# A change to a kernel

A Trainium2 kernel in Tile. Each change is traced through the code before it is run; then its result is given, and at the end why.

## The inputs

From the reference program:

~~~python
D_MODEL = 2048
BATCH = 1
SEQ = 256
DEPTH = 1
DEC_BATCH = 8
DEC_SEQ = 8
PAST_LEN = 1024
PAGE_SIZE = 128
D_CONV = D_MODEL // 2
CONV_WIDTH = 3
HEAD_DIM = 64
N_HEADS = (D_MODEL // 2) // HEAD_DIM
N_KV_HEADS = N_HEADS // 4
GROUP = N_HEADS // N_KV_HEADS
D_ATTN = N_HEADS * HEAD_DIM
D_KV = N_KV_HEADS * HEAD_DIM
WINDOW = 128
NUM_BUCKETS = 32
MAX_DISTANCE = 128
D_FF = -(-8 * D_MODEL // (3 * 256)) * 256
EPS = 1e-6
SPLIT_SIZES = (D_CONV, D_CONV, D_CONV, D_ATTN, D_KV, D_KV, D_MODEL, D_MODEL)
D_IN_PROJ = 3 * D_CONV + D_ATTN + 2 * D_KV + 2 * D_MODEL
kernel_name = 'hybrid_shortconv_swa_sink_decoder_step'
_drawn_inputs = setup_inputs
def setup_inputs(seed: int = 0) -> dict:
    key = jax.random.key(seed)
    ks = jax.random.split(key, 20)
    f32 = jnp.float32
    wc = min(WINDOW, PAST_LEN)
    def nrm(k, shape, scale):
        return jax.random.normal(k, shape, f32) * scale
    return {
        'x_prompt': nrm(ks[0], (BATCH, SEQ, D_MODEL), 1.0),
        'x_sample': nrm(ks[1], (DEC_BATCH, DEC_SEQ, D_MODEL), 1.0),
        'cache_k': nrm(ks[2], (DEPTH, DEC_BATCH, wc, N_KV_HEADS, HEAD_DIM), 1.0),
        'cache_v': nrm(ks[3], (DEPTH, DEC_BATCH, wc, N_KV_HEADS, HEAD_DIM), 1.0),
        'state_conv': nrm(ks[4], (DEPTH, DEC_BATCH, CONV_WIDTH - 1, D_CONV), 1.0),
        'rel_bias': nrm(ks[5], (NUM_BUCKETS, N_HEADS), 0.5),
        'w_in': nrm(ks[6], (DEPTH, D_MODEL, D_IN_PROJ), D_MODEL ** -0.5),
        'w_conv': nrm(ks[7], (DEPTH, CONV_WIDTH, D_CONV), CONV_WIDTH ** -0.5),
        'w_conv_out': nrm(ks[8], (DEPTH, D_CONV, D_MODEL), D_CONV ** -0.5),
        'sinks': nrm(ks[9], (DEPTH, N_HEADS), 0.5),
        'w_attn_out': nrm(ks[10], (DEPTH, D_ATTN, D_MODEL), D_ATTN ** -0.5),
        'w_o': nrm(ks[11], (DEPTH, D_MODEL, D_MODEL), D_MODEL ** -0.5),
        'g_mix': 1.0 + nrm(ks[12], (DEPTH, D_MODEL), 0.02),
        'g_ffn': 1.0 + nrm(ks[13], (DEPTH, D_MODEL), 0.02),
        'w_gate': nrm(ks[14], (DEPTH, D_MODEL, D_FF), D_MODEL ** -0.5),
        'w_up': nrm(ks[15], (DEPTH, D_MODEL, D_FF), D_MODEL ** -0.5),
        'w_down': nrm(ks[16], (DEPTH, D_FF, D_MODEL), D_FF ** -0.5),
        'g_final': 1.0 + nrm(ks[17], (D_MODEL,), 0.02),
    }
def setup_inputs(seed=0):
    import zlib
    import numpy as np
    out = dict(_drawn_inputs(seed))
    spreads = {}
    factors = {'sinks': 8.0, 'g_ffn': 4.149, 'g_final': 2.825}
    for name, (base, spread) in spreads.items():
        noise = np.random.default_rng([zlib.crc32(name.encode()), seed]).standard_normal(out[name].shape)
        drawn = base * np.exp(spread * noise) if base else spread * noise
        out[name] = __import__('jax').numpy.asarray(drawn.astype(out[name].dtype))
    for name, factor in factors.items():
        out[name] = (out[name] * factor).astype(out[name].dtype)
    return out
~~~

## The kernel

This version passes the check below. Parts that the changes do not touch are left out, as marked.

~~~python
import math
from contextlib import ExitStack
import concourse.bass as bass
import concourse.tile as tile
from concourse import mybir
from concourse._compat import with_exitstack
F32 = mybir.dt.float32
F32R = mybir.dt.float32r
AF = mybir.ActivationFunctionType
ALU = mybir.AluOpType
AX = mybir.AxisListType
PSUM = bass.MemoryType.PSUM
D = 2048
TP, NB, TS = 256, 8, 8
T = TP + NB * TS
DC = 1024
NH, NKV, HD, GRP = 16, 4, 64, 4
DKV = NKV * HD
WIN = 128
NBK = 32
FF = 5632
EPS = 1e-6
NEG = -1.0e30
P = 128
KC = D // P
CW = 256
KT = 4
O_B, O_C, O_H, O_Q = 0, DC, 2 * DC, 3 * DC
O_GC = O_Q + NH * HD
O_GA = O_GC + D
EL = 384
VX = 16 + KC * T
LAG = 3
VW = 16
E0 = D - 512
TR = T - P
NS = 5
JS = T // NS
NP = 8
JT = T // NP
JR = P // NP
JM = 2 * JT - JR
XB = [1] * 4 + [2] * 6
LEAD_X, LEAD_C, LEAD_A, LEAD_M, LEAD_F, LEAD_L = 16, 8, 8, 24, 40, 48
TOK = [(0, 128), (128, 128), (256, 64)]
@with_exitstack
def hybrid_layer(ctx: ExitStack, tc: tile.TileContext, a: dict, o: list):
    nc = tc.nc
    y_0, y_r, nk_p, nv_p, nk_s, nv_s, ncv = o
    w_in, w_kv, w_co, w_ao, w_o, w_g, w_u, w_d = (
        a[n] for n in ("w_in", "w_kv", "w_conv_out", "w_attn_out", "w_o", "w_gate", "w_up", "w_down")
    )
    cst = ctx.enter_context(tc.tile_pool(name="cst", bufs=1))
    wp = ctx.enter_context(tc.tile_pool(name="wp", bufs=3))
    wk = ctx.enter_context(tc.tile_pool(name="wk", bufs=2))
    acc = ctx.enter_context(tc.tile_pool(name="acc", bufs=4, space=PSUM))
    aux_p = ExitStack()
    aux = [aux_p.enter_context(tc.tile_pool(name="aux", bufs=4, space=PSUM))]
    dr = ctx.enter_context(tc.tile_pool(name="dr", bufs=1, space=bass.MemoryType.DRAM))
    def ps_acc(name):
        return acc.tile([P, 512], F32, tag="acc", name=name)
    def ps_aux(name):
        return aux[0].tile([P, 512], F32, tag="aux", name=name)
    uid = [0]
    def u(s):
        uid[0] += 1
        return f"{s}_{uid[0]}"
    def after(*marks):
        es = ExitStack()
        for m in marks:
            es.enter_context(tc.issue_after(m.ins))
        return es
    UL = TP + 2 + NB * (TS + 2)
    def tmp(tag, name):
        return wk.tile([P, UL], F32, tag=tag, name=u(name))
    def raw_tile():
        return wp.tile([P, KT, CW], F32, tag="wraw", name=u("wraw"), bufs=4)
    def placed(ap):
        return ap.rearrange("p (s j) -> p s j", s=NP)
    def turns(ap):
        return ap.rearrange("p s (i b) -> p i s b", b=4)
    def fives(ap):
        return ap.rearrange("p (s j) -> p s j", s=NS)
    def rows_in(flat, lead, step, at):
        def row(k):
            return fives(flat[:, lead:lead + NS * step])[:, :, at(k):at(k) + JS]
        return row
    def row_tiles(pool, names, n, lead, tags=None):
        step = n * JS + 16
        size = -(-(lead + NS * step) // JS) * JS
        tiles = [pool.tile([P, size], F32R, tag=t, name=n_) for n_, t in zip(names, tags or names)]
        return [rows_in(t, lead, step, lambda k: k * JS) for t in tiles]
    def part_tiles():
        hi = wp.tile([P, KT, CW], F32R, tag="whi", name=u("whi"), bufs=3)
        lo = wp.tile([P, KT, CW], F32R, tag="wlo", name=u("wlo"), bufs=3)
        return hi, lo
    def split_to(hi, lo, src):
        last["hi"] = nc.scalar.activation(hi, src, AF.Copy)
        last["lo"] = nc.vector.tensor_sub(lo, src, hi.bitcast(F32))
    def load_cols(w, k0, n, c0, behind=()):
        raw = raw_tile()
        mark["load"] = nc.sync.dma_start(raw[:, :n, :], w[c0 // CW, :, k0:k0 + n, :])
        hi, lo = part_tiles()
        with after(*behind):
            split_to(hi[:, :n, :], lo[:, :n, :], raw[:, :n, :])
        return hi, lo
# ... lines 107 to 109 left out
    last = {}
    def tick():
        if side_work[0] is not None:
            with after(*last.values()):
                next(side_work[0], None)
    def passes(order, end):
        seq, low = [], []
        for k, c in order:
            if end and low and low[-1][1] != c:
                seq, low = seq + low, []
            seq += [(k, c, 0), (k, c, 1)]
            low.append((k, c, 2))
            if len(low) > LAG:
                seq.append(low.pop(0))
        return seq + low
    def product(load, nk, xh, xl, name, tiles=None, loaded=None):
        ps = [ps_acc(u(name)) for _ in range(2)]
        k0 = 0
        for n in tiles or [min(KT, nk - k) for k in range(0, nk, KT)]:
            hi, lo = load(k0, n)
            if loaded:
                loaded()
            order = [(k, c) for k in range(n) for c in range(2)]
            if k0 + n == nk:
                order.sort(key=lambda kc: kc[1])
            for k, c, i in passes(order, k0 + n == nk):
                kc = k0 + k
                w, x = ((hi, xh), (hi, xl), (lo, xh))[i]
                last["mm"] = nc.tensor.matmul(
                    turns(fives(ps[c][:, :T])), w[:, k, c * P:(c + 1) * P], turns(x(kc)),
                    start=(kc == 0 and i == 0), stop=(kc == nk - 1 and i == 2),
                )
            k0 += n
            while pending:
                with after(last["lo"], last["mm"]):
                    pending.pop(0)()
            tick()
        return ps
    def two_parts(src, tags=("ta", "tb")):
        n = src.shape[-1]
        hi, lo = (wk.tile([P, UL], F32R, tag=t, name=u("part"))[:, :n] for t in tags)
        nc.scalar.activation(hi, src, AF.Copy)
        nc.vector.tensor_sub(lo, src, hi.bitcast(F32))
        return hi, lo
    def nudge(rows, weights, n):
        x, w = (bass.AP(r.tensor, r.offset, [list(r.ap[0]), [1, m]]) for r, m in ((rows(0), n), (weights(0), P)))
        nc.tensor.matmul(ps_aux(u("nudge"))[:, :n], w, x, start=True, stop=True)
    def over_partitions(out, parts):
        for i, x in enumerate(parts):
            nc.tensor.matmul(out, ones_r, x, start=i == 0, stop=i == 1)
    def flip(ap):
        *rest, (step, n) = ap.ap
        return bass.AP(ap.tensor, ap.offset + (n - 1) * step, [*rest, (-step, n)])
    ident = cst.tile([P, P], F32, name="ident")
    ones = cst.tile([P, 1], F32, name="ones")
    ones_r = cst.tile([P, P], F32R, name="ones_r")
    nc.vector.memset(ones, 1.0)
    nc.vector.tensor_copy(ones_r, ones.to_broadcast([P, P]))
    st_sb = cst.tile([P, 8, 2 * NB], F32, name="st_sb")
    sink_bc = cst.tile([P, NH], F32, name="sink_bc")
    nsink = cst.tile([P, NH], F32, name="nsink")
    sink_s = cst.tile([P, 1], F32, name="sink_s")
    bias_s = cst.tile([P, WIN + TS], F32, name="bias_s")
    blk = cst.tile([64, NB], F32, name="blk")
    rb = cst.tile([P, T], F32, name="rb")
    rbsq = cst.tile([P, T], F32, name="rbsq")
    rbq = cst.tile([P, T], F32, name="rbq")
    def rstd_of(ss, shape, name, pool, out=None):
        v = pool.tile(shape, F32, tag=f"rs_v{shape[1]}", name=u(name))
        nc.vector.tensor_scalar(v, ss, 1.0 / D, EPS, op0=ALU.mult, op1=ALU.add)
        return inv_root(v, shape, name, pool, out)
    def inv_root(v, shape, name, pool, out=None):
        s = pool.tile(shape, F32, tag=f"rs_s{shape[1]}", name=u(name))
        r = pool.tile(shape, F32, tag=f"rs_r{shape[1]}", name=u(name))
        last["root"] = nc.scalar.activation(s, v, AF.Sqrt)
        nc.vector.reciprocal(r, s)
        nc.vector.scalar_tensor_tensor(s, r, -0.5, r, op0=ALU.mult, op1=ALU.mult)
        nc.vector.tensor_mul(s, s, v)
        out = r if out is None else out
        last["inv"] = nc.vector.scalar_tensor_tensor(out, s, 1.5, r, op0=ALU.add, op1=ALU.mult)
        return out
    def sum_root(ss, shape, name, pool):
        v, s, r = (pool.tile(shape, F32, name=name + x) for x in "vsr")
        nc.scalar.activation(s, ss, AF.Sqrt, bias=eps, scale=1.0 / D)
        nc.scalar.activation(v, ss, AF.Identity, bias=eps, scale=1.0 / D)
        nc.vector.reciprocal(r, s)
        nc.vector.scalar_tensor_tensor(s, r, -0.5, r, op0=ALU.mult, op1=ALU.mult)
        nc.vector.tensor_mul(s, s, v)
        nc.vector.scalar_tensor_tensor(r, s, 1.5, r, op0=ALU.add, op1=ALU.mult)
        return r
    xp = ctx.enter_context(tc.tile_pool(name="xp", bufs=1))
    xh, xl = row_tiles(xp, ("xh_t", "xl_t"), KC, LEAD_X, ("xh", "xl"))
    xv = xp.tile([P, VX + 56], F32, name="xv")
    g_mix, g_ffn, wcv, g_fin = xv[:, 0:VW], xv[:, VX:VX + 16], xv[:, VX + 16:VX + 40], xv[:, VX + 40:]
    hT = xv[:, VW:VX].rearrange("p (k t) -> p k t", k=KC)
    e_scr = dr.tile([NH, EL], F32, name="e_scr")
    def in_pair(c0, name, **kw):
        return product(lambda k0, n: load_cols(w_in, k0, n, c0), KC, xh, xl, name, **kw)
    zp = ExitStack()
    zz = zp.enter_context(tc.tile_pool(name="zz", bufs=1, side="right"))
    qs = zz.tile([P, 2, NB, GRP * TS], F32, name="qs")
    kT = zz.tile([P, 2, T], F32, name="kT")
    vT = zz.tile([P, 2, T], F32, name="vT")
    vn = [zz.tile([P, DKV], F32, name=f"vn{t}") for t in range(3)]
    xacc = zz.tile([P, T], F32, name="xacc")
    rel = zz.tile([NBK, NH], F32, name="rel")
    oh = zz.tile([NBK, WIN], F32, name="oh")
    rel_r = zz.tile([NBK, 2, NH], F32R, name="rel_r")
    oh_r = zz.tile([NBK, WIN], F32R, name="oh_r")
    sp = ExitStack()
    st = sp.enter_context(tc.tile_pool(name="st", bufs=1))
    def x_load(i, eng=nc.sync):
        c0, c1 = (VW + sum(XB[:j]) * T if 0 < j < len(XB) else j and VX + 56 for j in (i, i + 1))
        return eng.dma_start(xv[:, c0:c1], a["x_v"][:, c0:c1])
    x_load(0)
    first_w = wp.tile([P, KT // 2, 2 * DKV], F32, tag="wraw", name="first_w", bufs=4)
    nc.scalar.dma_start(first_w[:, 0, 0:CW], w_kv[0, :, 0, 0:CW])
    nc.sync.dma_start(first_w[:, 0, CW:], w_kv[0, :, 0, CW:])
    behind = x_load(1, nc.scalar)
    first_root = st.tile([P, 1], F32, name="first_root")
# ... lines 230 to 233 left out
    )
    wm = ps_aux("wm")
    one = lambda n: nc.const_aps.tensor(1.0, [P, n], mybir.dt.bfloat16)
    for n in [CW] * 15 + [P] * 7:
        nc.tensor.matmul(wm[:, :n], one(P), one(n), start=True, stop=True)
    def x_prep(kc):
        if kc == 0:
            m1 = nc.vector.tensor_scalar(xh(kc), fives(hT[:, kc, :]), g_mix[:, kc:kc + 1], None, op0=ALU.mult)
        else:
            m1 = nc.scalar.activation(xh(kc), fives(hT[:, kc, :]), AF.Copy, scale=g_mix[:, kc:kc + 1])
        m2 = nc.vector.scalar_tensor_tensor(
            xl(kc), fives(hT[:, kc, :]), g_mix[:, kc:kc + 1], xh(kc).bitcast(F32),
            op0=ALU.mult, op1=ALU.subtract,
        )
        mark[kc] = (m1, m2)
    CK = 2 * DKV
    pairs = {0: first_w}
    def load_kv(k0, n):
        if k0 - k0 % 2 not in pairs:
            pairs[k0] = wp.tile([P, KT // 2, CK], F32, tag="wraw", name=u("wraw"), bufs=4)
        raw = pairs[k0 - k0 % 2][:, k0 % 2:]
# ... lines 255 to 259 left out
        hi = wp.tile([P, KT // 2, CK], F32R, tag="whi", name=u("whi"), bufs=3)
        lo = wp.tile([P, KT // 2, CK], F32R, tag="wlo", name=u("wlo"), bufs=3)
# ... lines 262 to 265 left out
                last["lo"] = nc.vector.tensor_sub(lo[:, 0, :], raw[:, 0, :], hi[:, 0, :].bitcast(F32))
# ... lines 267 to 272 left out
    def kv_product(tiles, x_after):
        ps = [ps_acc(u("kv")) for _ in range(4)]
        k0 = 0
        x_prep(0)
        for i, n in enumerate(tiles):
# ... lines 278 to 290 left out
            for k, c, m in seq:
# ... lines 292 to 296 left out
                w, x = ((hi, xh), (hi, xl), (lo, xh))[m]
                last["mm"] = nc.tensor.matmul(
                    turns(fives(ps[c][:, :T])), w[:, k, c * P:(c + 1) * P], turns(x(kc)),
                    start=(kc == 0 and m == 0), stop=(kc == KC - 1 and m == 2),
                )
            k0 += n
# ... lines 303 to 306 left out
    gate = st.tile([P, 1], F32, name="gate")
    def small_loads():
        behind = nc.gpsimd.tensor_copy(gate, xh(7)[:, 0, 0:1].bitcast(F32))
        with after(behind):
            nc.gpsimd.dma_start(rel, a["rel_bias"])
            nc.gpsimd.dma_start(oh, a["c_onehot"])
            nc.gpsimd.dma_start(sink_bc, sk[0].partition_broadcast(P))
            nc.gpsimd.dma_start(sink_s, bass.AP(sk.tensor, sk.offset, [[1, NH], [0, TS], [1, 1]]))
            nc.gpsimd.dma_start(st_sb, a["state_t"])
            nc.gpsimd.dma_start(blk, a["c_block"])
    def squares(*chunks):
        for k in chunks:
            t = tmp("t" + "abcd"[k % 4], "sq")[:, :T] if k else xacc
            nc.scalar.activation(t, hT[:, k, :], AF.Square)
            if k:
                nc.vector.tensor_add(xacc, xacc, t)
    def start_rest():
        yield
# ... lines 325 to 338 left out
    for _ in side_work[0]:
        pass
    for c in range(2):
        nc.scalar.activation(kT[:, c, :], ps_kv[c][:, :T], AF.Copy)
    for c in range(2):
        nc.scalar.activation(vT[:, c, :], ps_kv[2 + c][:, :T], AF.Copy)
    sp.close()
    class spare:
        @staticmethod
        def tile(shape, dtype, tag, name):
            return tmp({"v": "tb", "s": "tc", "r": "td"}[tag[3]], name)[:, :shape[1]]
    def first_norm():
        squares(12, 13, 14, 15)
        nc.vector.tensor_scalar(nsink, sink_bc, -1.0, None, op0=ALU.mult)
        e_sb = pr.tile([P, 2, 2 * WIN], F32, tag="w", name="e_sb", bufs=1).rearrange("p g k -> p (g k)")[:NH, :EL]
        nc.vector.memset(e_sb, NEG)
        parts = two_parts(xacc)
        nc.vector.tensor_copy(oh_r, oh)
        nc.scalar.activation(rel_r[:, 0], rel, AF.Copy)
        nc.vector.tensor_sub(rel_r[:, 1], rel, rel_r[:, 0].bitcast(F32))
        yield
        prb, pe_ = ps_aux("prb"), ps_aux("pe_")
        for i in range(2):
            nc.tensor.matmul(pe_[:NH, :WIN], rel_r[:, i], oh_r, start=i == 0, stop=i == 1)
        over_partitions(prb[:, :T], parts)
        rstd_of(prb[:, :T], [P, T], "r1", spare, out=rb)
        nc.vector.tensor_scalar(rbq, rb, HD ** -0.5, None, op0=ALU.mult)
        for z in (vT, kT):
            for c in range(2):
                nc.vector.tensor_mul(z[:, c, :], z[:, c, :], rb)
        nc.vector.tensor_mul(rbsq, rb, rb)
        nc.vector.tensor_copy(e_sb[:, WIN - 1:2 * WIN - 1], pe_[:NH, :WIN])
        nc.gpsimd.dma_start(e_scr, e_sb)
        nc.gpsimd.dma_start(
            bias_s, bass.AP(e_scr.tensor, e_scr.offset + WIN - TS, [[EL, NH], [1, TS], [1, WIN + TS]])
        )
        for _ in range(3):
            yield
    yp = ExitStack()
    yy = yp.enter_context(tc.tile_pool(name="yy", bufs=1))
    cv_h, cv_l = row_tiles(yy, ("cv_h", "cv_l"), 8, LEAD_C)
    at_row = 2 * NS * JS + JS
    at_t = yy.tile([P, LEAD_A + 8 * at_row + 16], F32R, name="at_t")
    def at_rows(part):
        return [rows_in(at_t, LEAD_A + ch * at_row, 2 * JS + 16, lambda _: part * JS)(0) for ch in range(8)]
    at_h, at_l = (rows.__getitem__ for rows in (at_rows(0), at_rows(1)))
    g18 = yy.tile([P, 8, 2 + 2 * NB], F32, name="g18")
    pr_p = ExitStack()
    pr = pr_p.enter_context(tc.tile_pool(name="pr", bufs=1, side="right"))
    k2 = pr.tile([P, NKV, 2, TP], F32R, name="k2")
    k2h, k2l = k2[:, :, 0], k2[:, :, 1]
    sides = pr.tile([P, 2, WIN], F32, name="sides")
# ... lines 391 to 396 left out
    def q2(ch, par):
        o = LEAD_A + ch * at_row + par * TP
        return at_t[:, o:o + TP]
    def kv_natural(t):
# ... lines 401 to 408 left out
        if t > 0:
            kn = pr.tile([P, 4, WIN], F32, tag="s", name=u("kn"), bufs=3).rearrange("p g k -> p (g k)")[:, :DKV]
# ... lines 411 to 419 left out
    def cache_shift():
        for b in range(0, NB, 2):
            for dst, src in ((nk_s, a["cache_k"]), (nv_s, a["cache_v"])):
                with after(mark["load"]):
                    nc.sync.dma_start(
                        dst[0, b:b + 2, 0:WIN - TS].rearrange("b t h d -> t b (h d)"),
                        src[0, b:b + 2, TS:WIN].rearrange("b t h d -> t b (h d)"),
                    )
                yield
    def bias_load(kv, gp):
        bias = pr.tile([P, 2, 2 * WIN], F32, tag="bias", name=u("bias"), bufs=2)
        nc.gpsimd.dma_start(
            bias,
            bass.AP(
                e_scr.tensor, e_scr.offset + (kv * GRP + gp * 2) * EL, [[1, P], [EL, 2], [1, 2 * WIN]]
            ),
        )
        return bias
    def prompt_scores(kv, gp, bias):
        j, par = kv // 2, kv % 2
        s = pr.tile([P, 4, WIN], F32, tag="s", name=u("s"), bufs=3)
# ... lines 441 to 451 left out
        w = pr.tile([P, 2, 2 * WIN], F32, tag="w", name=u("w"), bufs=1)
# ... lines 453 to 458 left out
    def prompt_softmax(kv, gp, s):
        h0 = kv * GRP + gp * 2
        mx = wk.tile([P, 2, 2], F32, tag="mx", name=u("mx"))
        den = wk.tile([P, 2, 2], F32, tag="den", name=u("den"))
        es = wk.tile([P, 2, 2], F32, tag="es", name=u("es"))
# ... lines 464 to 476 left out
    def prompt_norm(s, den, es):
        nc.vector.tensor_add(den, den, es)
        nc.vector.reciprocal(den, den)
        for n in range(4):
            nc.vector.tensor_scalar(s[:, n], s[:, n], den[:, n // 2, n % 2:n % 2 + 1], None, op0=ALU.mult)
    def prompt_pt(s):
        pt = pr.tile([P, 3, 2 * WIN], F32, tag="pT", name=u("pT"), bufs=4)
# ... lines 484 to 494 left out
    def prompt_pv(j, gp, pts):
# ... lines 496 to 504 left out
        for g in range(2):
            src = po.rearrange("p (b g s j) -> p g b s j", b=2, g=2, j=JS)[:, g]
            ch = j * 4 + gp * 2 + g
            two_to(*(x(ch)[:, 0:TP // JS, :].rearrange("p (b s) j -> p b s j", b=2) for x in (at_h, at_l)), src)
    def two_to(dh, dl, src):
        nc.scalar.activation(dh, src, AF.Copy)
        nc.vector.tensor_sub(dl, src, dh.bitcast(F32))
# ... lines 512 to 534 left out
    def sample_attention(sm):
        kf = sm.tile([P, NB, 2, W2], F32, name="kf")
        for h in range(0, NB, 2):
            nc.gpsimd.dma_start(kf[:, h:h + 2, :, 0:WIN], a["cache_kt"][:, h:h + 2])
        s = sm.tile([P, NB, W2], F32, name="s_s")
# ... lines 540 to 563 left out
        def vals(b):
            cv = sm.tile([P, DKV], F32, tag="ckv", name=u("cv"), bufs=8)
            nc.gpsimd.dma_start(cv, a["cache_v"][0, b].rearrange("t h d -> t (h d)"))
            return cv
        cvs = {b: vals(b) for b in range(NB)}
        mx = wk.tile([P, NB], F32, tag="smx", name="smx")
        den = wk.tile([P, NB], F32, tag="sden", name="sden")
        es = wk.tile([P, NB], F32, tag="ses", name="ses")
# ... lines 572 to 585 left out
        pn = sm.tile([P, NB, TS], F32, name="pnew")
        nc.vector.tensor_copy(pn, s[:, :, WIN:W2])
        yield
        ptw = sm.tile([P, NB * P], F32, name="ptw")
# ... lines 590 to 596 left out
        pns = sm.tile([64, P], F32, name="pns")
        nc.vector.tensor_copy(pns, pp[:64, 0:P])
        ptn = sm.tile([64, NB, P], F32, name="ptn")
# ... lines 600 to 631 left out
    def keys_twice():
        for kv in range(NKV):
            j, r0 = kv // 2, kv % 2 * 64
            src = kT[r0:r0 + 64, j, 0:TP]
            for o0 in (r0, 64 - r0):
                nc.scalar.activation(k2h[o0:o0 + 64, kv, :], src, AF.Copy)
            for o0 in (r0, 64 - r0):
                nc.vector.tensor_sub(k2l[o0:o0 + 64, kv, :], src, k2h[r0:r0 + 64, kv, :].bitcast(F32))
            yield
    def kv_work():
        yield from first_norm()
        for t in range(3):
            kv_natural(t)
            yield
        yield from keys_twice()
    def attention():
        yield from prompt_attention()
        pr_p.close()
        with tc.tile_pool(name="sm", bufs=1, side="right") as sm:
            yield from sample_attention(sm)
# ... lines 652 to 675 left out
        ps = in_pair(O_C + cp * CW, "C")
# ... lines 677 to 680 left out
        ps = in_pair(O_H + cp * CW, "H")
# ... lines 682 to 707 left out
        ps = in_pair(O_B + cp * CW, "B")
# ... lines 709 to 723 left out
    mm = mp_.enter_context(tc.tile_pool(name="mm", bufs=1, side="right"))
    m_h, m_l = row_tiles(mm, ("m_h", "m_l"), KC, LEAD_M)
    def conv_state():
        nc.gpsimd.dma_start(ncv, g18)
        yield
        yield from cache_shift()
    side_work[0] = conv_state()
    for mp in range(8):
        c0 = mp * CW
# ... lines 733 to 740 left out
        ps = product(
            lambda k0, n: load_cols(w_co, k0, n, c0), 8,
            cv_h, cv_l, "yc",
        )
        for c in range(2):
            nc.vector.tensor_mul(sg["gc", c], ps[c][:, :T], sg["gc", c])
        ps = product(
            lambda k0, n: load_cols(w_ao, k0, n, c0), 8, at_h, at_l, "ya",
        )
# ... lines 750 to 755 left out
    hp = ctx.enter_context(tc.tile_pool(name="hp", bufs=1))
    hacc = hp.tile([P, T], F32, name="hacc")
    rb2 = hp.tile([P, T], F32, name="rb2")
    hh, hl = row_tiles(xp, ("hh_t", "hl_t"), KC, LEAD_X, ("xh", "xl"))
    for mp in range(8):
        c0 = mp * CW
        ps = product(
            lambda k0, n: load_cols(w_o, k0, n, c0), KC,
            m_h, m_l, "wo",
        )
# ... lines 766 to 781 left out
    aux[0] = ctx.enter_context(tc.tile_pool(name="aux2", bufs=3, space=PSUM))
    row_p = ctx.enter_context(tc.tile_pool(name="row_p", bufs=1, space=PSUM))
    rowacc = row_p.tile([P, 512], F32, name="rowacc")
    fp = ctx.enter_context(tc.tile_pool(name="fp", bufs=1))
    op = ctx.enter_context(tc.tile_pool(name="op", bufs=1))
    FH = (28, 16)
    A_ALL = NP * (FH[0] * JM + 32) + LEAD_L + FH[0] * P
    ylow = op.tile([P, E0], F32, name="ylow")
    def a_rows(half):
        nf = FH[half]
        per = nf // 2
        step = per * JM + 16
        flat = fp.tile([P, LEAD_F + A_ALL], F32R, tag="at", name=u("a_t"))[:, LEAD_F:]
        ends = [2 * NP * step + LEAD_L + i * nf * P for i in range(3)]
        def move(k):
            g = k // per * NP * step
            return placed(flat[:, g:g + NP * step])[:, :, k % per * JM:(k % per + 1) * JM]
        low, first = (lambda k, e=e: flat[:, e + k * P:e + (k + 1) * P] for e in ends[:2])
        return move, low, first, flat[:, ends[2]:] if half else None
    def parts_of(row):
        return placed(row[:, 0:P]), placed(row[:, P:])
    def h_parts(k):
        return parts_of(hT[:, k, :])
    def down(half, c0):
        nf, f0 = FH[half], half * FH[0]
        ps = [ps_acc(u("dn")) for _ in range(4)]
        low = ps_aux(u("dl")) if c0 < E0 else rowacc
        sets = [[k] for k in range(0, nf, 2)]
        sets[-2:] = [sets[-2] + sets[-1]]
        for i, k0s in enumerate(sets):
            parts = {}
            for k0 in k0s:
                raw = wp.tile([P, 2, 512], F32, tag="wraw", name=u("wraw"), bufs=4)
                nc.sync.dma_start(raw, w_d[c0 // 512, :, f0 + k0:f0 + k0 + 2, :])
                hi = wp.tile([P, 2, 512], F32R, tag="whi", name=u("whi"), bufs=3)
                lo = wp.tile([P, 2, 512], F32R, tag="wlo", name=u("wlo"), bufs=3)
                split_to(hi, lo, raw)
                for j in range(2):
                    parts[k0 + j] = (hi[:, j, :], lo[:, j, :])
            end = i == len(sets) - 1
            order = [(k, c) for k in parts for c in range(4)]
            if end or i == 0:
                order.sort(key=lambda kc: kc[1])
            for k, c, m in passes(order, end):
                cs = slice(c * P, (c + 1) * P)
                if m == 0:
                    nc.tensor.matmul(
                        turns(placed(ps[c])), parts[k][0][:, cs], turns(a_move(k)), start=k == 0, stop=False
                    )
                elif m == 1 and c == 0:
                    nc.tensor.matmul(
                        low, a_low(k), parts[k][0], start=k == 0, stop=k == nf - 1 and c0 < E0
                    )
                elif m == 2:
                    last["mm"] = nc.tensor.matmul(
                        turns(placed(ps[c])[:, :, 0:JT]), parts[k][1][:, cs], turns(a_move(k)[:, :, 0:JT]),
                        start=False, stop=k == nf - 1,
                    )
            if pending and i % 2 == 1:
                with after(last["lo"], last["mm"]):
                    pending.pop(0)()
        mark["out"] = []
        for c in range(4):
            k = c0 // P + c
            got, (first, rest) = placed(ps[c]), h_parts(k)
            nc.vector.tensor_add(first, first, got[:, :, 0:JR])
            nc.vector.tensor_add(rest, rest, got[:, :, JR:JT])
            mark["out"].append(nc.vector.tensor_add(rest, rest, got[:, :, JT:]))
        if c0 < E0:
            ys = ylow[:, c0:c0 + 512]
            if half == 0:
                nc.scalar.activation(ys, low, AF.Copy)
            else:
                nc.vector.tensor_add(ys, low, ys)
    for half in range(2):
        f0 = 0 if half == 0 else FH[0]
        nf = FH[half]
        a_move, a_low, a_first, free = a_rows(half)
        for fpair in range(nf // 2):
            c0 = (f0 + fpair * 2) * P
            if half == 0 and fpair == 1:
                nudge(hh, hl, P)
            psg = product(
                lambda k0, n: load_cols(w_g, k0, n, c0), KC,
                hh, hl, "fg",
            )
            if half == 0 and fpair == 0:
                pss = ps_aux("pss2")
                over_partitions(pss[:, :T], two_parts(hacc, ("tc", "td")))
                rstd_of(pss[:, :T], [P, T], "r2", hp, out=rb2)
            gs = []
            for c in range(2):
                t, t2 = tmp("ta", "gs")[:, :T], tmp("tb", "sg")[:, :T]
                nc.vector.tensor_mul(t, psg[c][:, :T], rb2)
                last["sig"] = nc.scalar.activation(t2, t, AF.Sigmoid)
                nc.vector.tensor_mul(t, t, t2)
                nc.vector.tensor_mul(t, t, rb2)
                gs.append(t)
            if half == 1 and fpair == 0:
                nudge(hh, hl, P)
            psu = product(
                lambda k0, n: load_cols(w_u, k0, n, c0), KC,
                hh, hl, "fu",
            )
            for c in range(2):
                nc.vector.tensor_mul(gs[c], psu[c][:, :T], gs[c])
                f = fpair * 2 + c
                (first, rest), row = parts_of(gs[c]), a_move(f)
                nc.scalar.activation(row[:, :, JR:JT], rest, AF.Copy)
                last["hi"] = nc.scalar.activation(row[:, :, 0:JR], first, AF.Copy)
                nc.vector.tensor_sub(row[:, :, JT:], rest, row[:, :, JR:JT].bitcast(F32))
                last["lo"] = nc.vector.tensor_sub(placed(a_low(f)), first, row[:, :, 0:JR].bitcast(F32))
                if half == 1:
                    nc.scalar.activation(a_first(f), gs[c][:, 0:P], AF.Copy)
        if half == 1:
            ya = xp.tile([P, 2, D], F32, tag="xh", name="ya")
            y0, gfb = ya[:, 0, :], ya[:, 1, :]
            nc.gpsimd.dma_start(gfb, a["g_final"].partition_broadcast(P))
            ssf = op.tile([P, 4], F32, name="ssf")
            yacc = op.tile([P, TR], F32, name="yacc")
            def row_squares(i, src):
                jk = op.tile([P, 512], F32, tag="jk", name=u("jk"))
                nc.scalar.activation(
                    jk[:, :src.shape[-1]], src, AF.Square, scale=D ** -0.5, accum_out=ssf[:, i:i + 1]
                )
            def rows_of(c0):
                pt = ps_aux(u("fa"))
                for c in range(4):
                    nc.tensor.transpose(pt[:, c * P:(c + 1) * P], hT[:, c0 // P + c, 0:P], ident)
                y = y0[:, c0:c0 + 512]
                nc.vector.tensor_add(y, pt, ylow[:, c0:c0 + 512])
                row_squares(c0 // 512, y)
                nc.vector.tensor_mul(y, y, gfb[:, c0:c0 + 512])
            def rest_square(k):
                sq = tmp("td", "sq")[:, :TR] if k else yacc
                nc.scalar.activation(sq, hT[:, k, P:T], AF.Square)
                return sq
            def rest_factor(k):
                rest = hT[:, k, P:T]
                last["hi"] = nc.scalar.activation(rest, rest, AF.Copy, scale=g_fin[:, k:k + 1])
            def rest_of(chunks):
                for k in chunks:
                    sq = rest_square(k)
                    if k:
                        nc.vector.tensor_add(yacc, yacc, sq)
                    rest_factor(k)
            warm = op.tile([P, 1], F32, name="warm")
            eps = op.tile([P, 1], F32, name="eps")
            nc.vector.memset(eps, EPS)
            with after(last["sig"]):
                nc.scalar.activation(warm, ones, AF.Sqrt)
        for c0 in range(0, D if half == 0 else E0, 512):
            down(half, c0)
            if half == 1:
                pending.append(lambda c0=c0: rows_of(c0))
                pending.append(lambda c0=c0: rest_of(range(c0 // P, c0 // P + 4)))
    nf = FH[1]
    es = slice(E0, D)
    held = []
    more = xp.tile([P, 5 * KT * CW], F32R, tag="xl", name="more")
    blocks = [t[:, i * KT * CW:(i + 1) * KT * CW].rearrange("p (k n) -> p k n", k=2) for t in (free, more) for i in range(5)]
    for j in range(nf // 2):
        raw = wp.tile([P, 2, 512], F32, tag="wraw", name=u("wraw"), bufs=4)
        nc.sync.dma_start(raw, w_d[E0 // 512, :, FH[0] + 2 * j:FH[0] + 2 * j + 2, :])
        if j < 5:
            hi, lo = blocks[2 * j:2 * j + 2]
        else:
            hi = wp.tile([P, 2, 512], F32R, tag="whi", name=u("whi"), bufs=3)
            lo = wp.tile([P, 2, 512], F32R, tag="wlo", name=u("wlo"), bufs=3)
        with after(*(mark["out"][j:j + 1] if j == 2 else mark["out"][3:] if j > 2 else ())):
            split_to(hi, lo, raw)
        held += [(hi[:, i, :], lo[:, i, :]) for i in range(2)]
    ps = [ps_acc(u("dn")) for _ in range(4)]
    sets = [(k, k + 1) for k in range(0, nf, 2)]
    sets[-2:] = [sets[-2] + sets[-1]]
    for i, ks in enumerate(sets):
        end = i == len(sets) - 1
        order = [(k, c) for k in ks for c in range(4)]
# ... lines 960 to 969 left out
                last["mm"] = nc.tensor.matmul(
                    turns(placed(ps[c])[:, :, 0:JT]), held[k][1][:, cs], turns(a_move(k)[:, :, 0:JT]),
                    start=False, stop=k == nf - 1, skip_group_check=True,
                )
# ... lines 974 to 976 left out
    s3, h3, v, s, r = (op.tile([P, 1], F32, name=n) for n in ("s3", "h3", "vf", "sf", "rr"))
# ... lines 978 to 981 left out
    for c in range(4):
# ... lines 983 to 987 left out
        sqs.append(rest_square(k))
        with after(last["out"]):
            if c:
                nc.vector.tensor_add(yacc, yacc, sqs[c - 1])
            if c < 2:
                last["out"] = nc.vector.tensor_add(first, first, got[:, :, 0:JR])
    nc.vector.tensor_add(yacc, yacc, sqs[3])
    for c in (2, 3):
        k = E0 // P + c
        first, _ = h_parts(k)
        nc.vector.tensor_add(first, first, placed(ps[c])[:, :, 0:JR])
    for c in range(4):
        rest_factor(E0 // P + c)
    for k in range(nf):
        (wh, wl), xhk, xlk = held[k], a_first(k), a_low(k)
        for m, x in enumerate((xhk, xlk)):
            last["mm"] = nc.tensor.matmul(rowacc, x, wh, start=False, stop=k == nf - 1 and m == 1)
        if k == 3:
            with after(last["mm"]):
                pn = ps_aux("pn")
                nc.tensor.matmul(pn[:, :TR], ones_r.bitcast(F32), yacc, start=True, stop=True)
                for c in range(4):
                    last["mm"] = nc.tensor.matmul(
                        rowacc[:, c * P:(c + 1) * P], hT[:, E0 // P + c, 0:P], ident, start=False, stop=False,
                        is_transpose=True,
                    )
# ... lines 1014 to 1016 left out
    for k0, k1 in ((0, 3), (3, 5), (5, 8), (8, 10), (10, 13), (13, 15), (15, KC)):
        yq = yqs[k0 // 5][:, k0 % 5:k0 % 5 + k1 - k0]
        with after(*ahead):
            ahead = (nc.vector.tensor_mul(yq, hT[:, k0:k1, P:T], rf.unsqueeze(1).to_broadcast([P, k1 - k0, TR])),)
        nc.sync.dma_start(y_r[:, k0:k1, :], yq)
    row_squares(3, rowacc)
    part = ssf[:, 3:4]
    nc.scalar.activation(s, part, AF.Sqrt, bias=s3)
# ... lines 1025 to 1038 left out
    nc.vector.scalar_tensor_tensor(y0[:, es], rowacc, r, gfb[:, es], op0=ALU.mult, op1=ALU.mult)
    send(E0, D)
_INS = ['x_v', 'cache_k', 'cache_kt', 'cache_v', 'state_t', 'rel_bias', 'w_in', 'w_kv',
        'w_conv_out', 'sinks', 'w_attn_out', 'w_o', 'w_gate', 'w_up', 'w_down', 'g_final']
_OUTS = [(P, D), (P, KC, T - P), (1, 1, WIN, NKV, HD), (1, 1, WIN, NKV, HD),
         (1, NB, WIN, NKV, HD), (1, NB, WIN, NKV, HD), (P, 8, 2 + 2 * NB)]
def _bucket(dist):
    half = NBK // 2
    if dist < half:
        return dist
    return min(half + int(math.log(dist / half) / math.log(WIN / half) * (NBK - half)), NBK - 1)
def kernel(**inputs):
    import numpy as _np
    import concourse.bacc as _bacc
    import concourse.tile as _tile
    from concourse import mybir as _mybir
    from concourse.bass_utils import run_bass_kernel_spmd as _run
    onehot = _np.zeros((NBK, WIN), _np.float32)
    for c in range(WIN):
        onehot[_bucket(c), c] = 1.0
    block = _np.zeros((64, NB), _np.float32)
    for r in range(64):
        block[r, r // TS] = 1.0
    def by_feature(rows):
        return _np.asarray(rows).T.reshape(-1, P, rows.shape[0]).transpose(1, 0, 2)
    x = _np.concatenate([_np.asarray(inputs[n]).reshape(-1, D) for n in ("x_prompt", "x_sample")])
    vec = _np.concatenate([_np.asarray(inputs[n]).reshape(-1, P) for n in ("g_mix", "g_ffn", "w_conv", "g_final")])
    inputs["x_v"] = _np.concatenate([vec.T[:, :16], by_feature(x).reshape(P, -1), vec.T[:, 16:]], axis=1)
    inputs["state_t"] = by_feature(_np.asarray(inputs["state_conv"]).reshape(2 * NB, DC))
    inputs["cache_kt"] = _np.asarray(inputs["cache_k"]).reshape(NB, WIN, 2, P).transpose(3, 0, 2, 1)
    def by_block(w, n=CW):
        return w.reshape(-1, P, w.shape[1] // n, n).transpose(2, 1, 0, 3)
    w = _np.asarray(inputs["w_in"])[0]
    heads = _np.arange(NH * HD).reshape(2, 2, 4, HD).transpose(0, 2, 1, 3).reshape(-1)
    o_q, o_k, o_gc = 3 * DC, 3 * DC + NH * HD, 3 * DC + NH * HD + 2 * DKV
    inputs["w_in"] = by_block(_np.concatenate([w[:, :o_q], w[:, o_q + heads], w[:, o_gc:]], axis=1))
    inputs["w_kv"] = by_block(w[:, o_k:o_gc], 2 * DKV)
    inputs["w_attn_out"] = by_block(_np.asarray(inputs["w_attn_out"])[0][heads])
    for n in ("w_conv_out", "w_o", "w_gate", "w_up"):
        inputs[n] = by_block(_np.asarray(inputs[n])[0])
    inputs["w_down"] = by_block(_np.asarray(inputs["w_down"])[0], 512)
    nc = _bacc.Bacc("TRN2", target_bir_lowering=False, num_devices=1)
    arrays, args, outs = {}, {}, []
    for name, v in [(n, inputs[n]) for n in _INS] + [("c_onehot", onehot), ("c_block", block)]:
        v = _np.ascontiguousarray(v)
        arrays[f"in_{name}_dram"] = v
        args[name] = nc.dram_tensor(f"in_{name}_dram", v.shape, _mybir.dt.from_np(v.dtype), kind="ExternalInput").ap()
    for i, shape in enumerate(_OUTS):
        outs.append(nc.dram_tensor(f"out_{i}_dram", shape, F32, kind="ExternalOutput").ap())
    with _tile.TileContext(nc) as tc:
        hybrid_layer(tc, args, outs)
    r = _run(nc, [arrays], core_ids=[0])
    res = [r.results[0][f"out_{i}_dram"] for i in range(len(_OUTS))]
    ncv = _np.asarray(res.pop()).transpose(2, 1, 0)
    rest = _np.asarray(res[1]).transpose(2, 1, 0).reshape(T - P, D)
    res[:2] = _np.concatenate([res[0], rest[:TP - P]])[None], rest[TP - P:].reshape(NB, TS, D)
    res.insert(4, ncv[:2].reshape(1, 1, 2, DC))
    return (*res, ncv[2:].reshape(1, NB, 2, DC))
~~~

## The check

Each version is built for the chip and then run in the instruction-level simulator with its race detector on. The run must end, and the outputs must be finite and agree with the reference within bounds. A version can fail by a data race, a semaphore race, a deadlock, NaN or inf, wrong values, a read of memory that it has not written, or a refusal by the build. The simulator fills memory that was never written with NaN and refuses most reads of bytes that still belong to an earlier tile. Tile gives a tile its slot at its first write; tiles of one tag take their slots in the order in which the code first writes them, while other ready work may be reordered; a deadlock over slots is found when the kernel is built. The race detector takes semaphore waits and drains, with what follows from them, as order. Queue order serves between TensorE's matmuls and transposes, except in the row-tile case below; on another engine it does not order a compute instruction's write after an earlier compute instruction's read, whatever the distance. It also counts as data races, when nothing orders them, two engines on one PSUM bank and 32-partition quadrant, reads included; two matmuls from different row tiles of one tiling mode into one bank and quadrant; and two Pool instructions in which different Q7 cores both read or both write the same 16 partitions, the cores being counted from each operand's start partition. A wait on an engine's compute instruction covers its earlier compute instructions. Most reads of SBUF or PSUM bytes last written under another tensor's name are refused, padding included.

## Change 1, to the kernel above

~~~diff
--- before.py
+++ after.py
@@ -145,18 +145,16 @@
                     pending.pop(0)()
             tick()
         return ps
-    def two_parts(src, tags=("ta", "tb")):
-        n = src.shape[-1]
-        hi, lo = (wk.tile([P, UL], F32R, tag=t, name=u("part"))[:, :n] for t in tags)
-        nc.scalar.activation(hi, src, AF.Copy)
-        nc.vector.tensor_sub(lo, src, hi.bitcast(F32))
+    def two_rows(src, hi, lo):
+        nc.scalar.activation(hi, fives(src), AF.Copy)
+        nc.vector.tensor_sub(lo, fives(src), hi.bitcast(F32))
         return hi, lo
     def nudge(rows, weights, n):
         x, w = (bass.AP(r.tensor, r.offset, [list(r.ap[0]), [1, m]]) for r, m in ((rows(0), n), (weights(0), P)))
         nc.tensor.matmul(ps_aux(u("nudge"))[:, :n], w, x, start=True, stop=True)
     def over_partitions(out, parts):
         for i, x in enumerate(parts):
-            nc.tensor.matmul(out, ones_r, x, start=i == 0, stop=i == 1)
+            nc.tensor.matmul(turns(fives(out)), ones_r, turns(x), start=i == 0, stop=i == 1)
     def flip(ap):
         *rest, (step, n) = ap.ap
         return bass.AP(ap.tensor, ap.offset + (n - 1) * step, [*rest, (-step, n)])
@@ -212,10 +210,7 @@
     vT = zz.tile([P, 2, T], F32, name="vT")
     vn = [zz.tile([P, DKV], F32, name=f"vn{t}") for t in range(3)]
     xacc = zz.tile([P, T], F32, name="xacc")
-    rel = zz.tile([NBK, NH], F32, name="rel")
-    oh = zz.tile([NBK, WIN], F32, name="oh")
-    rel_r = zz.tile([NBK, 2, NH], F32R, name="rel_r")
-    oh_r = zz.tile([NBK, WIN], F32R, name="oh_r")
+    relT = zz.tile([NH, NBK], F32, name="relT")
     sp = ExitStack()
     st = sp.enter_context(tc.tile_pool(name="st", bufs=1))
     def x_load(i, eng=nc.sync):
@@ -308,8 +303,7 @@
     def small_loads():
         behind = nc.gpsimd.tensor_copy(gate, xh(7)[:, 0, 0:1].bitcast(F32))
         with after(behind):
-            nc.gpsimd.dma_start(rel, a["rel_bias"])
-            nc.gpsimd.dma_start(oh, a["c_onehot"])
+            nc.gpsimd.dma_start(relT, a["rel_bias"].rearrange("b h -> h b"))
             nc.gpsimd.dma_start(sink_bc, sk[0].partition_broadcast(P))
             nc.gpsimd.dma_start(sink_s, bass.AP(sk.tensor, sk.offset, [[1, NH], [0, TS], [1, 1]]))
             nc.gpsimd.dma_start(st_sb, a["state_t"])
@@ -352,14 +346,14 @@
         nc.vector.tensor_scalar(nsink, sink_bc, -1.0, None, op0=ALU.mult)
         e_sb = pr.tile([P, 2, 2 * WIN], F32, tag="w", name="e_sb", bufs=1).rearrange("p g k -> p (g k)")[:NH, :EL]
         nc.vector.memset(e_sb, NEG)
-        parts = two_parts(xacc)
-        nc.vector.tensor_copy(oh_r, oh)
-        nc.scalar.activation(rel_r[:, 0], rel, AF.Copy)
-        nc.vector.tensor_sub(rel_r[:, 1], rel, rel_r[:, 0].bitcast(F32))
-        yield
-        prb, pe_ = ps_aux("prb"), ps_aux("pe_")
-        for i in range(2):
-            nc.tensor.matmul(pe_[:NH, :WIN], rel_r[:, i], oh_r, start=i == 0, stop=i == 1)
+        parts = two_rows(xacc, at_h(7), at_l(7))
+        at, one_each = [_bucket(c) for c in range(WIN)], NBK // 2
+        nc.gpsimd.tensor_copy(e_sb[:, WIN - 1:WIN - 1 + one_each], relT[:, :one_each])
+        for b in range(one_each, NBK):
+            c, n = WIN - 1 + at.index(b), at.count(b)
+            nc.gpsimd.tensor_copy(e_sb[:, c:c + n], relT[:, b:b + 1].to_broadcast([NH, n]))
+        yield
+        prb = ps_aux("prb")
         over_partitions(prb[:, :T], parts)
         rstd_of(prb[:, :T], [P, T], "r1", spare, out=rb)
         nc.vector.tensor_scalar(rbq, rb, HD ** -0.5, None, op0=ALU.mult)
@@ -367,7 +361,6 @@
             for c in range(2):
                 nc.vector.tensor_mul(z[:, c, :], z[:, c, :], rb)
         nc.vector.tensor_mul(rbsq, rb, rb)
-        nc.vector.tensor_copy(e_sb[:, WIN - 1:2 * WIN - 1], pe_[:NH, :WIN])
         nc.gpsimd.dma_start(e_scr, e_sb)
         nc.gpsimd.dma_start(
             bias_s, bass.AP(e_scr.tensor, e_scr.offset + WIN - TS, [[EL, NH], [1, TS], [1, WIN + TS]])
@@ -798,28 +791,59 @@
             return placed(flat[:, g:g + NP * step])[:, :, k % per * JM:(k % per + 1) * JM]
         low, first = (lambda k, e=e: flat[:, e + k * P:e + (k + 1) * P] for e in ends[:2])
         return move, low, first, flat[:, ends[2]:] if half else None
+    def a_fives():
+        step = FH[0] * JS + 16
+        part = -(-NS * step // JS) * JS
+        flat = fp.tile([P, LEAD_F + A_ALL], F32R, tag="at", name=u("a_t"))
+        return [rows_in(flat, LEAD_C + i * part, step, lambda k: k * JS) for i in range(2)]
     def parts_of(row):
         return placed(row[:, 0:P]), placed(row[:, P:])
     def h_parts(k):
         return parts_of(hT[:, k, :])
-    def down(half, c0):
-        nf, f0 = FH[half], half * FH[0]
+    def down_weights(half, c0, k0):
+        raw = wp.tile([P, 2, 512], F32, tag="wraw", name=u("wraw"), bufs=4)
+        k = half * FH[0] + k0
+        nc.sync.dma_start(raw, w_d[c0 // 512, :, k:k + 2, :])
+        hi = wp.tile([P, 2, 512], F32R, tag="whi", name=u("whi"), bufs=3)
+        lo = wp.tile([P, 2, 512], F32R, tag="wlo", name=u("wlo"), bufs=3)
+        split_to(hi, lo, raw)
+        return {k0 + j: (hi[:, j, :], lo[:, j, :]) for j in range(2)}
+    def sets_of(nf):
+        sets = [(k, k + 1) for k in range(0, nf, 2)]
+        sets[-2:] = [sets[-2] + sets[-1]]
+        return sets
+    def down_first(c0):
+        nf = FH[0]
         ps = [ps_acc(u("dn")) for _ in range(4)]
-        low = ps_aux(u("dl")) if c0 < E0 else rowacc
-        sets = [[k] for k in range(0, nf, 2)]
-        sets[-2:] = [sets[-2] + sets[-1]]
-        for i, k0s in enumerate(sets):
+        sets = sets_of(nf)
+        for i, ks in enumerate(sets):
             parts = {}
-            for k0 in k0s:
-                raw = wp.tile([P, 2, 512], F32, tag="wraw", name=u("wraw"), bufs=4)
-                nc.sync.dma_start(raw, w_d[c0 // 512, :, f0 + k0:f0 + k0 + 2, :])
-                hi = wp.tile([P, 2, 512], F32R, tag="whi", name=u("whi"), bufs=3)
-                lo = wp.tile([P, 2, 512], F32R, tag="wlo", name=u("wlo"), bufs=3)
-                split_to(hi, lo, raw)
-                for j in range(2):
-                    parts[k0 + j] = (hi[:, j, :], lo[:, j, :])
+            for k in ks[::2]:
+                parts |= down_weights(0, c0, k)
             end = i == len(sets) - 1
-            order = [(k, c) for k in parts for c in range(4)]
+            order = [(k, c) for k in ks for c in range(4)]
+            if end or i == 0:
+                order.sort(key=lambda kc: kc[1])
+            for k, c, m in passes(order, end):
+                w, x = ((0, a_hi), (0, a_lo), (1, a_hi))[m]
+                last["mm"] = nc.tensor.matmul(
+                    turns(fives(ps[c][:, :T])), parts[k][w][:, c * P:(c + 1) * P], turns(x(k)),
+                    start=k == 0 and m == 0, stop=k == nf - 1 and m == 2,
+                )
+        for c in range(4):
+            k = c0 // P + c
+            nc.vector.tensor_add(hT[:, k, :], ps[c][:, :T], hT[:, k, :])
+    def down(c0):
+        nf = FH[1]
+        ps = [ps_acc(u("dn")) for _ in range(4)]
+        low = ps_aux(u("dl"))
+        sets = sets_of(nf)
+        for i, ks in enumerate(sets):
+            parts = {}
+            for k in ks[::2]:
+                parts |= down_weights(1, c0, k)
+            end = i == len(sets) - 1
+            order = [(k, c) for k in ks for c in range(4)]
             if end or i == 0:
                 order.sort(key=lambda kc: kc[1])
             for k, c, m in passes(order, end):
@@ -830,7 +854,7 @@
                     )
                 elif m == 1 and c == 0:
                     nc.tensor.matmul(
-                        low, a_low(k), parts[k][0], start=k == 0, stop=k == nf - 1 and c0 < E0
+                        low, a_low(k), parts[k][0], start=k == 0, stop=k == nf - 1
                     )
                 elif m == 2:
                     last["mm"] = nc.tensor.matmul(
@@ -847,27 +871,23 @@
             nc.vector.tensor_add(first, first, got[:, :, 0:JR])
             nc.vector.tensor_add(rest, rest, got[:, :, JR:JT])
             mark["out"].append(nc.vector.tensor_add(rest, rest, got[:, :, JT:]))
-        if c0 < E0:
-            ys = ylow[:, c0:c0 + 512]
-            if half == 0:
-                nc.scalar.activation(ys, low, AF.Copy)
-            else:
-                nc.vector.tensor_add(ys, low, ys)
+        nc.scalar.activation(ylow[:, c0:c0 + 512], low, AF.Copy)
     for half in range(2):
         f0 = 0 if half == 0 else FH[0]
         nf = FH[half]
-        a_move, a_low, a_first, free = a_rows(half)
+        if half == 0:
+            a_hi, a_lo = a_fives()
+        else:
+            a_move, a_low, a_first, free = a_rows(half)
         for fpair in range(nf // 2):
             c0 = (f0 + fpair * 2) * P
-            if half == 0 and fpair == 1:
-                nudge(hh, hl, P)
             psg = product(
                 lambda k0, n: load_cols(w_g, k0, n, c0), KC,
                 hh, hl, "fg",
             )
             if half == 0 and fpair == 0:
                 pss = ps_aux("pss2")
-                over_partitions(pss[:, :T], two_parts(hacc, ("tc", "td")))
+                over_partitions(pss[:, :T], two_rows(hacc, a_hi(FH[0] - 1), a_lo(FH[0] - 1)))
                 rstd_of(pss[:, :T], [P, T], "r2", hp, out=rb2)
             gs = []
             for c in range(2):
@@ -877,8 +897,6 @@
                 nc.vector.tensor_mul(t, t, t2)
                 nc.vector.tensor_mul(t, t, rb2)
                 gs.append(t)
-            if half == 1 and fpair == 0:
-                nudge(hh, hl, P)
             psu = product(
                 lambda k0, n: load_cols(w_u, k0, n, c0), KC,
                 hh, hl, "fu",
@@ -886,13 +904,15 @@
             for c in range(2):
                 nc.vector.tensor_mul(gs[c], psu[c][:, :T], gs[c])
                 f = fpair * 2 + c
+                if half == 0:
+                    split_to(a_hi(f), a_lo(f), fives(gs[c]))
+                    continue
                 (first, rest), row = parts_of(gs[c]), a_move(f)
                 nc.scalar.activation(row[:, :, JR:JT], rest, AF.Copy)
                 last["hi"] = nc.scalar.activation(row[:, :, 0:JR], first, AF.Copy)
                 nc.vector.tensor_sub(row[:, :, JT:], rest, row[:, :, JR:JT].bitcast(F32))
                 last["lo"] = nc.vector.tensor_sub(placed(a_low(f)), first, row[:, :, 0:JR].bitcast(F32))
-                if half == 1:
-                    nc.scalar.activation(a_first(f), gs[c][:, 0:P], AF.Copy)
+                nc.scalar.activation(a_first(f), gs[c][:, 0:P], AF.Copy)
         if half == 1:
             ya = xp.tile([P, 2, D], F32, tag="xh", name="ya")
             y0, gfb = ya[:, 0, :], ya[:, 1, :]
@@ -931,8 +951,10 @@
             with after(last["sig"]):
                 nc.scalar.activation(warm, ones, AF.Sqrt)
         for c0 in range(0, D if half == 0 else E0, 512):
-            down(half, c0)
-            if half == 1:
+            if half == 0:
+                down_first(c0)
+            else:
+                down(c0)
                 pending.append(lambda c0=c0: rows_of(c0))
                 pending.append(lambda c0=c0: rest_of(range(c0 // P, c0 // P + 4)))
     nf = FH[1]
@@ -1001,7 +1023,7 @@
     for k in range(nf):
         (wh, wl), xhk, xlk = held[k], a_first(k), a_low(k)
         for m, x in enumerate((xhk, xlk)):
-            last["mm"] = nc.tensor.matmul(rowacc, x, wh, start=False, stop=k == nf - 1 and m == 1)
+            last["mm"] = nc.tensor.matmul(rowacc, x, wh, start=k == m == 0, stop=k == nf - 1 and m == 1)
         if k == 3:
             with after(last["mm"]):
                 pn = ps_aux("pn")
@@ -1053,9 +1075,6 @@
     import concourse.tile as _tile
     from concourse import mybir as _mybir
     from concourse.bass_utils import run_bass_kernel_spmd as _run
-    onehot = _np.zeros((NBK, WIN), _np.float32)
-    for c in range(WIN):
-        onehot[_bucket(c), c] = 1.0
     block = _np.zeros((64, NB), _np.float32)
     for r in range(64):
         block[r, r // TS] = 1.0
@@ -1079,7 +1098,7 @@
     inputs["w_down"] = by_block(_np.asarray(inputs["w_down"])[0], 512)
     nc = _bacc.Bacc("TRN2", target_bir_lowering=False, num_devices=1)
     arrays, args, outs = {}, {}, []
-    for name, v in [(n, inputs[n]) for n in _INS] + [("c_onehot", onehot), ("c_block", block)]:
+    for name, v in [(n, inputs[n]) for n in _INS] + [("c_block", block)]:
         v = _np.ascontiguousarray(v)
         arrays[f"in_{name}_dram"] = v
         args[name] = nc.dram_tensor(f"in_{name}_dram", v.shape, _mybir.dt.from_np(v.dtype), kind="ExternalInput").ap()
~~~

### Trace

1. Hunks in order.
 - `two_parts` becomes `two_rows(src, hi, lo)`: wk tags ta/tb/tc/td lose the F32R parts.
 - `over_partitions` views `out` through `turns(fives(...))` and `x` through `turns(...)`.
 - zz loses `rel`, `oh`, `rel_r`, `oh_r` and gains `relT` [16, 32].
 - `small_loads`: one transposing DMA replaces two.
 - `first_norm`: parts go to `at_h(7)`, `at_l(7)`. The table `e_sb` is built by 17 Pool copies, and PSUM tile `pe_` goes.
 - `a_fives`, `down_weights`, `sets_of` and `down_first` are new; `down` serves half 1 only.
 - `ylow` is written by one ACT copy. Two nudges go. Half 0 splits into `a_hi`/`a_lo`.
 - `rowacc` gets its start flag in the last loop. `c_onehot` leaves the host code.

2. `two_rows(xacc, at_h(7), at_l(7))`: does the row lie inside `at_t`? `at_row` = 2*5*64+64 = 704 and step = 144. Row 7 leads at 8+4928 = 4936 and spans 720, ending at 5656. The tile has 8+5632+16 = 5656 columns, an exact fit. Hi takes 0:64 and lo 64:128 of each 144, so they are disjoint. `fives(xacc)` is [P,5,64], the same shape as hi. ACT writes F32R, DVE subtracts the bitcast, both in SBUF.

3. Can the scratch destroy a q row? `q2(7, par)` starts at 4936+256*par, over the same bytes. `q_out` is left out, so its body is not guessed. Queries are scaled by `rbq`, which `first_norm` writes after the prb matmuls read the scratch. A q row that used `rbq` is therefore coded later, and Tile makes its write wait for the PE reads. All of it is under the one name `at_t`, written before it is read. Pool yy opens before `first_norm` is run, and st is closed earlier; reuse of st bytes is a tracked release.

4. `over_partitions`: `prb[:, :T]` is [P,320], viewed as [P,5,64] and turned to [P,16,5,4]. `turns(x)` has the same four dims. Element (s, j) goes to column 64s+j, so `rstd_of(prb[:, :T])` sees token order. The output is 1280 bytes in one bank, start on i=0 and stop on i=1. This is the form that `product` uses with F32R operands.

5. The bias table. Old: `pe_[h, c] = rel[_bucket(c), h]` at columns 127..254. New: columns 127..142 take `relT[:, :16]`, right since `_bucket(c) = c` below 16. Could `at.index(b)` miss a bucket and raise? Bucket 16+k begins at 16*8^(k/16): 16, 18.2, 20.7, 23.6, up to 112.4 for k=15. Each interval is wider than 2, so each holds an integer. First trip b=16: c=16..18, n=3, columns 143..145. Last b=31: c=113..127, n=15, columns 240..254. Buckets rise monotonically, so each run is contiguous and none is skipped. `_bucket` is a module function that exists when `kernel` runs.

6. Pool legality. `e_sb` and `relT` are SBUF fp32 on partitions 0..15, so only core 0 is involved and every operand starts at partition 0; no two cores touch a group. The source with step 0 is a read. The DVE memset before the copies and the DMA to `e_scr` after them are ordered by Tile's semaphores across engines. The copies write disjoint columns. The direct copy from `relT` is also exact in fp32, whereas the old pair of matmuls was split.

7. `relT` DMA: source `rel_bias` [32,16] rearranged to [16,32], steps 1 and 16, destination [16,32]. Does the layout move right? Partition h, column b reads rel[b, h]. The last dim is strided; the Trainium skill's DMA page says such a dim lowers to one descriptor per element, here 512 pairs spread over engines, slow but legal, with cast and accumulate absent. Whether the builder wants a permission for it is not stated. Removal of `oh`/`rel` leaves no printed reader of either, and `c_onehot` was read only there.

8. `a_fives` bounds. step = 28*64+16 = 1808 and NS*step = 9040. part = 142*64 = 9088. Part 0 spans 8..9048, part 1 spans 9096..18136. The tile is LEAD_F + A_ALL = 40 + (8*1824+48+3584 = 18224) = 18264. Row 27 uses 1728..1792 of 1808. No overlap, no overrun, and the "at" slot keeps its size.

9. `two_rows(hacc, a_hi(27), a_lo(27))` at fpair 0 writes rows that f=27 rewrites at fpair 13. The write there waits for the two PE reads through Tile; `down_first` then reads the newer data. Rows 0..27 are all written by `split_to` with f = 0..27 before the first `down_first`.

10. `down_first`, by hand. `sets_of(28)`: 14 pairs, last two merged as (24,25,26,27), so 13 sets. Set 0 loads k=0 and `parts` has 0 and 1; order sorted by c. For c=0: (0,0,0) start, (0,0,1), (1,0,0), and so on. Each bank's first matmul is k=0, m=0, so every bank gets one clear. A middle set, ks=(12,13), loads w_d[.., 12:14] and accumulates with neither flag. Last set: `ks[::2]` = 24, 26, two hi and two lo tiles against bufs 3. `passes(.., True)` flushes the low list at a change of c, so (27,c,2) ends bank c with stop. Each set's low passes are emitted before its `parts` dictionary is dropped. The three terms are hi·hi, hi·lo and lo·hi: `((0,a_hi),(0,a_lo),(1,a_hi))`.

11. Evacuation adds `ps[c][:, :T]` to `hT[:, k, :]` in place, token for token. Is a contribution lost or doubled? Old half 0 held the low part of the first 128 tokens in `ylow` or `rowacc`. Now hi·lo for all 320 tokens is in ps and so in `hT`. `ylow` therefore carries half 1 only, which the ACT copy does; `rows_of` adds it once.

12. `rowacc`. Old start was in half 0 at c0=E0; that writer is gone. New `start=k == m == 0` is true only for k=0, m=0. Trip k=0, m=1 accumulates; after k=3 the four transposes of `hT` come with start=False, after the clear; k=15, m=1 stops. Could the clear wipe a partial sum? No printed line writes `rowacc` before the loop now. Lines 960-969 are left out; they serve `ps`, and both left operands of the row products, a_first and a_low, are in this printed loop. PE writes stay in issue order, so the clear precedes the transposes.

13. Half 1 reuse of "at": `a_rows(1)` takes a new name in the one slot. Its reads are `a_move` 0:64 (written as 0:16, 16:40, 40:64), `a_low`, `a_first`, and blocks in `free` written by `split_to`. Each is exact, with no padding of the older name read. The first write waits for release after the half 0 matmuls, which need nothing of half 1.

14. Removed nudges only read `hh`/`hl` into a throwaway bank; the following products carry their own waits. `pending` is filled only in half 1 as printed; the seven sets of `down` pop at i=1 and 3, once `pending` is filled, as before. PSUM stays 4+3+1 banks. SBUF shrinks in zz. `mark["out"]` is set by `down` before its use after the loop.

15. Weighing. No printed line shows a fault. The riskiest new access is the `at_h(7)` scratch inside the q rows, closed by `rbq` being computed after the matmuls that read it. Residual doubt is the strided `relT` load at build and any hidden caller of `two_parts`. The forecast is a pass.

Verdict before the run: it passes the check (chance of passing: 86 in 100).

### Result

The version passed the check. It also gave the right result on a Trainium2 chip.

## Why change 1 passed

A near version read memory that it had not written, or went out of bounds:

~~~text
RuntimeError: Attempt to read data for psum tensor rowacc_7520 (id: 160) accessed memory that's potentially conflicting with
  - spo_361_2750 (line 63, id: 72)
~~~

From that version to this one:

~~~diff
--- before.py
+++ after.py
@@ -837,5 +837,5 @@
         nf = FH[1]
         ps = [ps_acc(u("dn")) for _ in range(4)]
-        low = ps_aux(u("dl")) if c0 < E0 else rowacc
+        low = ps_aux(u("dl"))
         sets = sets_of(nf)
         for i, ks in enumerate(sets):
@@ -855,5 +855,5 @@
                 elif m == 1 and c == 0:
                     nc.tensor.matmul(
-                        low, a_low(k), parts[k][0], start=k == 0, stop=k == nf - 1 and c0 < E0
+                        low, a_low(k), parts[k][0], start=k == 0, stop=k == nf - 1
                     )
                 elif m == 2:
@@ -872,6 +872,5 @@
             nc.vector.tensor_add(rest, rest, got[:, :, JR:JT])
             mark["out"].append(nc.vector.tensor_add(rest, rest, got[:, :, JT:]))
-        if c0 < E0:
-            nc.scalar.activation(ylow[:, c0:c0 + 512], low, AF.Copy)
+        nc.scalar.activation(ylow[:, c0:c0 + 512], low, AF.Copy)
     for half in range(2):
         f0 = 0 if half == 0 else FH[0]
@@ -1025,5 +1024,5 @@
         (wh, wl), xhk, xlk = held[k], a_first(k), a_low(k)
         for m, x in enumerate((xhk, xlk)):
-            last["mm"] = nc.tensor.matmul(rowacc, x, wh, start=False, stop=k == nf - 1 and m == 1)
+            last["mm"] = nc.tensor.matmul(rowacc, x, wh, start=k == m == 0, stop=k == nf - 1 and m == 1)
         if k == 3:
             with after(last["mm"]):
~~~

The place most easily broken is the first write into `rowacc`. In the kernel before the change, `down` opened that bank with `start=k == 0` in half 0. The change removes this writer, so the last loop must open the bank itself: `start=k == m == 0` is true only for k=0, m=0. The later products, for which that expression is false, and the transposes after k=3, which keep `start=False`, then add to fresh data.

The near version kept `start=False` there. The PSUM page of the Trainium skill states the rule: a matmul without `first_mm` adds where the bit is set. The simulator therefore reads the old contents, and its message names `rowacc_7520` in conflict with `spo_361_2750`, an earlier tile. That this is the first product of the loop is likely; the message does not name the instruction. The other differing lines are inert, because the call `down(c0)` only has c0 below `E0`, so `c0 < E0` was always true.

Elsewhere the risks close too. The two parts of `a_fives` span 8 to 9048 and 9096 to 18136 of 18264 columns. All three product terms for half 0 land in `hT`, so `ylow` needs only half 1.

The trace in hindsight. The forecast was right. Step 12 decided it: the half 0 opener of `rowacc` is gone and `start=k == m == 0` replaces it. Its recount holds, as do steps 2, 5, 8 and 10 (5656 columns, 17 Pool copies, 18264 columns, 13 sets). Step 3 rests on the left-out `q_out` and infers that a q row is coded after `rbq`. Step 12 also reasoned past left-out lines of the last `ps` loop; the near version's message bears it out that nothing there opened `rowacc`. The result settles the doubts about the strided `relT` load and a hidden caller of `two_parts`: it built, and the chip run was right.

To carry over. When a change removes the early matmuls that opened a long-lived PSUM accumulator, check that the first remaining matmul into that bank carries `start`, ahead of any transposes or products issued with `start=False`.
